# A change to a kernel

A Trainium2 kernel in Tile. Each change is traced through the code before it is run; then its result is given, and at the end why.

## The inputs

From the reference program:

~~~python
D_MODEL = 1024
BATCH = 1
SEQ = 128
DEPTH = 2
DEC_BATCH = 1
DEC_SEQ = 256
PAST_LEN = 128
GRID_W = 64
HEAD_DIM = 64
D_MIX = D_MODEL
GROUP_W = D_MIX // 4
H_A = GROUP_W // HEAD_DIM
H_B = GROUP_W // HEAD_DIM
KV_B = H_B // 2
H_C = GROUP_W // HEAD_DIM
KV_C = H_C // 2
D_HY = GROUP_W
HY_ORDER = 2
HY_IN = (HY_ORDER + 1) * D_HY
SHORT_CONV = 3
FILTER_EMB = 33
FILTER_FW = 64
HY_FAST_DECAY = 0.3
HY_SLOW_DECAY = 1.5
HY_TARGET = 0.01
D_FF = 256 * ((8 * D_MODEL // 3 + 255) // 256)
N_MOD = 9
MLSTM_CHUNK = 64
Q_BLOCK = 128
WINDOW = 128
ROPE_BASE = 10000.0
EPS = 1e-6
IN_SIZES = (GROUP_W, GROUP_W, GROUP_W, GROUP_W, 2 * H_A, 2 * H_A,
            GROUP_W, KV_B * HEAD_DIM, KV_B * HEAD_DIM,
            GROUP_W, KV_C * HEAD_DIM, KV_C * HEAD_DIM,
            HY_IN)
N_IN = sum(IN_SIZES)
F32 = jnp.float32
kernel_name = 'hybrid_diffusion_trunk_step'
_first_inputs = setup_inputs
_narrow_inputs = setup_inputs
~~~

The reference program's inputs, by name, type and shape:

~~~text
x_prompt: float32 [1, 128, 1024]
x_sample: float32 [1, 256, 1024]
state_mlstm_C: float32 [1, 2, 2, 4, 64, 64]
state_mlstm_n: float32 [1, 2, 2, 4, 64]
state_mlstm_m: float32 [1, 2, 2, 4]
cache_gattn_k: float32 [1, 2, 128, 2, 64]
cache_gattn_v: float32 [1, 2, 128, 2, 64]
cache_swa_k: float32 [1, 2, 128, 2, 64]
cache_swa_v: float32 [1, 2, 128, 2, 64]
c: float32 [1, 1024]
c_ctx: float32 [1024]
w_ada: float32 [2, 1024, 9216]
b_ada: float32 [2, 9216]
g_ff1: float32 [2, 1024]
w1_gate: float32 [2, 1024, 2816]
w1_up: float32 [2, 1024, 2816]
w1_down: float32 [2, 2816, 1024]
g_mix: float32 [2, 1024]
w_in: float32 [2, 1024, 2832]
b_gates: float32 [2, 16]
g_mlstm: float32 [2, 256]
g_qnorm: float32 [2, 64]
g_knorm: float32 [2, 64]
sinks: float32 [2, 4]
conv_w: float32 [2, 3, 768]
conv_b: float32 [2, 768]
filt_w1: float32 [2, 33, 64]
filt_b1: float32 [2, 64]
filt_w2: float32 [2, 64, 64]
filt_b2: float32 [2, 64]
filt_w3: float32 [2, 64, 256]
filt_b3: float32 [2, 256]
filt_freq: float32 [2, 64]
hyena_bias: float32 [2, 256]
w_out: float32 [2, 1024, 1024]
g_ff2: float32 [2, 1024]
w2_gate: float32 [2, 1024, 2816]
w2_up: float32 [2, 1024, 2816]
w2_down: float32 [2, 2816, 1024]
g_final: float32 [1024]
~~~

## The kernel

This version passes the check below. Parts that the changes do not touch are left out, as marked.

~~~python
import math
from contextlib import ExitStack
import numpy as np
import concourse.bass as bass
import concourse.tile as tile
from concourse import mybir
from concourse._compat import with_exitstack
F32 = mybir.dt.float32
F32R = mybir.dt.float32r
BF16 = mybir.dt.bfloat16
I32 = mybir.dt.int32
AF = mybir.ActivationFunctionType
ALU = mybir.AluOpType
AX = mybir.AxisListType
P = 128
DM = 1024
KD = DM // P
NP_, NS = 128, 256
NT = NP_ + NS
DEPTH = 2
DFF = 2816
KF = DFF // P
NIN = 2832
HD = 64
EPS = 1e-6
NEG = -1.0e30
CW = 256
KC = 4
WCH = KC * CW
NMOD = 9
MAGIC = 12582912.0
STREAMS = ((0, NP_), (NP_, NS))
C_AQ, C_AK, C_AV, C_AO, C_AI, C_BQ, C_BK, C_CQ, C_CK, C_DU = 0, 256, 512, 768, 1024, 1040, 1296, 1552, 1808, 2064
# ... lines 34 to 83 left out
def trunk_kernel(ctx: ExitStack, tc: tile.TileContext, I: dict, C: dict, O: list):
    nc = tc.nc
    V, S, G, T = nc.vector, nc.scalar, nc.gpsimd, nc.tensor
    const = ctx.enter_context(tc.tile_pool(name="const", bufs=1))
    xp = ctx.enter_context(tc.tile_pool(name="xp", bufs=1))
    wst = ctx.enter_context(tc.tile_pool(name="wst", bufs=4))
    whi = ctx.enter_context(tc.tile_pool(name="whi", bufs=4))
    wlo = ctx.enter_context(tc.tile_pool(name="wlo", bufs=4))
    hx = ctx.enter_context(tc.tile_pool(name="hx", bufs=1))
    sm = ctx.enter_context(tc.tile_pool(name="sm", bufs=2))
    pmm = ctx.enter_context(tc.tile_pool(name="pmm", bufs=4, space=bass.MemoryType.PSUM))
    psm = ctx.enter_context(tc.tile_pool(name="psm", bufs=4, space=bass.MemoryType.PSUM))
    dram = ctx.enter_context(tc.tile_pool(name="dram", bufs=1, space=bass.MemoryType.DRAM))
    def mm(name):
        return pmm.tile([P, 512], F32, tag="mm", name=name)
    def small(name):
        return psm.tile([P, 512], F32, tag="sm", name=name)
    def bc(ap, shape):
        return ap.to_broadcast(shape)
    def cload(name, shape, src, pool=None, eng=None):
        t = (pool or const).tile(shape, F32, name=name)
        (eng or nc.gpsimd).dma_start(out=t, in_=src)
        return t
    XC = NT + 2
    def wide(i):
        return hx.tile([P, KD, XC], F32R, tag=f"w{i}", name=f"wide{i}")
    def flat(i, n):
        return hx.tile([P, KD * XC], F32, tag=f"w{i}", name=f"flat{i}")[:, :n]
    rows, ctile = {}, {}
    def columns(name, loads):
        vrow = sm.tile([P, P], F32, tag="vrow", bufs=2, name="vrow" + name)
# ... lines 115 to 119 left out
        def finish(pin=lambda ins: ins):
            t = const.tile([P, r0], F32, name="cols" + name)
            pv = small("pv" + name)
            pin(T.transpose(pv[:, :r0], vrow[:r0, :], ident[:r0, :r0]))
            pin(S.copy(t, pv[:, :r0]))
            ctile[name] = t
        return finish
    def col(name, i=0, n=1):
        g, r = rows[name]
        return ctile[g][:, r + i:r + i + n]
    def row128(ap):
        return ap.rearrange("l (k p) -> (l k) p", p=P)
# ... lines 132 to 137 left out
    ones = const.tile([P, P], F32, name="ones")
    V.memset(ones, 1.0)
    sc = const.tile([P, KD, 2], F32, name="sc")
    xt = xp.tile([P, KD, NT], F32, name="xt")
    x = [xt[:, k, :] for k in range(KD)]
    badd = const.tile([P, DEPTH, 72], F32, name="badd")
    bmul = const.tile([P, DEPTH, 72], F32, name="bmul")
    G.memset(bmul, 1.0)
    def ada_bias(l):
        S.copy(badd[:, l, :], col(f"b_ada{l}", 0, 72))
        for i in range(3):
            p0 = (3 * i + 1) * KD
            S.activation(out=badd[:, l, p0:p0 + KD], in_=badd[:, l, p0:p0 + KD], func=AF.Identity, bias=1.0)
    def ada_gain(g, i):
        p0 = (3 * i + 1) * KD
        S.copy(bmul[:, :, p0:p0 + KD], col(g, 0, 16).rearrange("p (l k) -> p l k", l=DEPTH))
        if i != 1:
            G.memset(bmul[:, :, p0 + KD:p0 + 2 * KD], 0.5)
    def residual_in(acc, sqs):
        cols_c()
        S.activation(out=sc[:, :, 0], in_=col("c_ctx", 0, 8), func=AF.Silu)
        S.activation(out=sc[:, :, 1], in_=col("c", 0, 8), func=AF.Silu)
# ... lines 160 to 173 left out
    def rsqrt(a, shape, tag):
        y = sm.tile(shape, F32, tag=tag + "y", name=tag + "y")
        t = sm.tile(shape, F32, tag=tag + "t", name=tag + "t")
        ai, yi = a.bitcast(I32), y.bitcast(I32)
        V.tensor_scalar(out=yi, in0=ai, scalar1=1, scalar2=None, op0=ALU.logical_shift_right)
        V.tensor_scalar(out=yi, in0=yi, scalar1=-1.0, scalar2=float(0x5F3759DF), op0=ALU.mult, op1=ALU.add)
        for _ in range(3):
            V.tensor_tensor(out=t, in0=a, in1=y, op=ALU.mult)
            V.scalar_tensor_tensor(out=t, in0=t, scalar=-0.5, in1=y, op0=ALU.mult, op1=ALU.mult)
            V.scalar_tensor_tensor(out=y, in0=t, scalar=1.5, in1=y, op0=ALU.add, op1=ALU.mult)
        return y
    def weights(src, nk, ncol, name):
        return weights_split(weights_load(src, nk, ncol, name), nk, ncol, name)
    def weights_load(src, nk, ncol, name):
        n = nk * ncol
        st = wst.tile([P, WCH], F32, tag="wst", name="st_" + name)
        nc.sync.dma_start(out=st[:, :n].rearrange("p (k f) -> p k f", k=nk), in_=src.rearrange("(k p) f -> p k f", p=P))
        return st
    split_ins = []
    def weights_split(st, nk, ncol, name):
        n = nk * ncol
        hi = whi.tile([P, WCH], F32R, tag="whi", name="hi_" + name)
        lo = wlo.tile([P, WCH], F32R, tag="wlo", name="lo_" + name)
        split_ins[:] = [S.copy(hi[:, :n], st[:, :n]),
                        V.tensor_tensor(out=lo[:, :n], in0=st[:, :n], in1=hi[:, :n].bitcast(F32), op=ALU.subtract)]
        return (hi[:, :n].rearrange("p (k f) -> p k f", k=nk), lo[:, :n].rearrange("p (k f) -> p k f", k=nk))
    def prod3(out, lh, ll, rh, rl, start, stop):
        T.matmul(out, lhsT=lh, rhs=rh, start=start, stop=False)
        T.matmul(out, lhsT=lh, rhs=rl, start=False, stop=False)
        T.matmul(out, lhsT=ll, rhs=rh, start=False, stop=stop)
    def split(src, hi, lo):
        S.copy(hi, src)
        V.tensor_tensor(out=lo, in0=src, in1=hi.bitcast(F32), op=ALU.subtract)
    mod = const.tile([P, DEPTH, 72, 2], F32, name="mod")
    junk = const.tile([P, P], F32, name="junk")
    def mcol(l, part, s, k):
        return mod[:, l, part * KD + k, s:s + 1]
    def ada_load(w, l, kt, n):
        nc.sync.dma_start(out=w, in_=I["w_ada"][l][:, kt * P:(kt + n) * P].rearrange("(k p) f -> p k f", p=P))
    def ada_finish(l, kt, n, sums):
        mp = mod[:, l, kt:kt + n, :]
        V.tensor_tensor(out=mp, in0=sums.rearrange("p (k s) -> p k s", s=2), in1=bc(badd[:, l, kt:kt + n].unsqueeze(2), [P, n, 2]), op=ALU.add)
        V.tensor_tensor(out=mp, in0=mp, in1=bc(bmul[:, l, kt:kt + n].unsqueeze(2), [P, n, 2]), op=ALU.mult)
    def ada_product(acc, w, n, k):
        for s in range(2):
            if k == 0:
                V.tensor_scalar(out=acc[:, s, :n * P], in0=w[:, 0, :], scalar1=sc[:, 0, s:s + 1], scalar2=None, op0=ALU.mult)
            else:
                V.scalar_tensor_tensor(out=acc[:, s, :n * P], in0=w[:, k, :], scalar=sc[:, k, s:s + 1], in1=acc[:, s, :n * P], op0=ALU.mult, op1=ALU.add)
    def ada_acc():
        return sm.tile([P, 2, 3 * P], F32, tag="adacc", bufs=2, name="adacc")
    def ada_reduce(acc, l, kt, n):
        pm = sm.tile([P, 6], F32, tag="adasum", bufs=2, name="adasum")
        for s in range(2):
            pt = small(f"ada{l}_{kt}")
            for m in range(n):
                T.transpose(pt[:, m * P:(m + 1) * P], acc[:, s, m * P:(m + 1) * P], ident)
            for m in range(n):
                S.activation(out=junk, in_=pt[:, m * P:(m + 1) * P], func=AF.Identity, accum_out=pm[:, 2 * m + s:2 * m + s + 1])
        ada_finish(l, kt, n, pm[:, :2 * n])
    def ada_steps(l, kt, n, stage):
        w = stage(n)
        ada_load(w, l, kt, n)
        yield True
        acc = ada_acc()
        for k in range(KD):
            ada_product(acc, w, n, k)
            if k < KD - 1:
                yield True
        ada_reduce(acc, l, kt, n)
    def stager(pair):
        turn = [0]
        def stage(n):
            turn[0] ^= 1
            return flat(2 * pair + turn[0], KD * n * P).rearrange("p (k f) -> p k f", k=KD)
        return stage
    def small_stage(n):
        return wst.tile([P, WCH], F32, tag="wst", name="wada").rearrange("p (k f) -> p k f", k=KD)
    class Filler:
        def __init__(self, units, stage):
            self.units, self.stage, self.run, self.credit = list(units), stage, [], 0.0
        def start(self):
            if self.units:
                g = ada_steps(*self.units.pop(0), self.stage)
                next(g)
                self.run.append(g)
        def __call__(self, steps):
            self.credit += steps
            while self.credit >= 1.0 and (self.run or self.units):
                self.credit -= 1.0
                while len(self.run) < 2 and self.units:
                    self.start()
                if next(self.run[0], None) is None:
                    self.run.pop(0)
        def begin(self):
            for _ in range(2):
                if len(self.run) < 2:
                    self.start()
        def drain(self):
            while self.run or self.units:
                self(1.0)
    class Norm:
        def __init__(self, name, l=0, sh=0, scl=0, early=True, pair=0):
            self.name, self.l, self.sh, self.scl, self.early, self.pair = name, l, sh, scl, early, pair
            self.acc = sm.tile([P, NT], F32, tag="sqacc", bufs=1, name="acc" + name)
        def prep(self, k):
            if k == 0 and self.early:
                self.xh, self.xl = wide(2 * self.pair), wide(2 * self.pair + 1)
            if k == 0:
                S.activation(out=self.acc, in_=x[k], func=AF.Square)
            else:
                sq = sm.tile([P, NT], F32, tag="nt", bufs=3, name="sq")
                S.activation(out=sq, in_=x[k], func=AF.Square)
                V.tensor_tensor(out=self.acc, in0=self.acc, in1=sq, op=ALU.add)
            if self.early:
                t = sm.tile([P, NT], F32, tag="nt", bufs=3, name="nt")
                for s, (t0, n) in enumerate(STREAMS):
                    S.activation(out=t[:, t0:t0 + n], in_=x[k][:, t0:t0 + n], func=AF.Identity, scale=mcol(self.l, self.scl, s, k))
                split(t, self.xh[:, k, :NT], self.xl[:, k, :NT])
        def rstd(self):
            return self.rms_root(self.rms_sum())
        def rms_sum(self):
            st = small("st" + self.name)
            for b in range(3):
                tb = slice(b * P, (b + 1) * P)
                T.matmul(st[:, b:b + 1], lhsT=self.acc[:, tb], rhs=ones[:, 0:1], start=True, stop=True)
            return st
        def rms_root(self, st):
            ms = sm.tile([P, 3], F32, tag="ms", name="ms")
            V.tensor_scalar(out=ms, in0=st[:, 0:3], scalar1=1.0 / DM, scalar2=EPS, op0=ALU.mult, op1=ALU.add)
            return rsqrt(ms, [P, 3], "nr")
        def shift_cols(self):
            b = mod[:, self.l, self.sh * KD:(self.sh + 1) * KD, :]
            split(b, self.xh[:, :, NT:XC], self.xl[:, :, NT:XC])
        def rbcast(self, r=None):
            r = r or self.rstd()
            dg = sm.tile([P, 3, P], F32, tag="dg", bufs=1, name="dg")
            V.tensor_tensor(out=dg, in0=bc(ident.unsqueeze(1), [P, 3, P]), in1=bc(r.unsqueeze(2), [P, 3, P]), op=ALU.mult)
            rb = small("rb" + self.name)
            T.matmul(rb[:, :NT], lhsT=ones, rhs=dg.rearrange("p b t -> p (b t)"), start=True, stop=True)
            self.r = sm.tile([P, NT], F32, tag="rbs", bufs=1, name="rbs")
            S.copy(self.r, rb[:, :NT])
        def alloc_h(self):
            th, tl = wide(2 - 2 * self.pair), wide(3 - 2 * self.pair)
            self.hh = [th[:, k, :NT] for k in range(KD)]
            self.hl = [tl[:, k, :NT] for k in range(KD)]
        def apply(self):
            self.alloc_h()
            for k in range(KD):
                self.apply_k(k)
        def apply_k(self, k):
            t = sm.tile([P, NT], F32, tag="nt", bufs=3, name="nt")
            for s, (t0, n) in enumerate(STREAMS):
                tb, shift = slice(t0, t0 + n), mcol(self.l, self.sh, s, k)
                if k % 2:
                    if s == 0:
                        V.tensor_tensor(out=t, in0=x[k], in1=self.r, op=ALU.mult)
                    S.activation(out=t[:, tb], in_=t[:, tb], func=AF.Identity, scale=mcol(self.l, self.scl, s, k), bias=shift)
                    if s == 1:
                        split(t, self.hh[k], self.hl[k])
                    continue
                V.scalar_tensor_tensor(out=t[:, tb], in0=x[k][:, tb], scalar=mcol(self.l, self.scl, s, k), in1=self.r[:, tb], op0=ALU.mult, op1=ALU.mult)
                S.activation(out=self.hh[k][:, tb], in_=t[:, tb], func=AF.Identity, bias=shift)
                V.scalar_tensor_tensor(out=self.hl[k][:, tb], in0=t[:, tb], scalar=shift, in1=self.hh[k][:, tb].bitcast(F32), op0=ALU.add, op1=ALU.subtract)
    def resid(k, ps, l, part):
        for s, (t0, n) in enumerate(STREAMS):
            V.scalar_tensor_tensor(out=x[k][:, t0:t0 + n], in0=ps[:, t0:t0 + n], scalar=mcol(l, part, s, k),
                                   in1=x[k][:, t0:t0 + n], op0=ALU.mult, op1=ALU.add)
    SPLIT = 12
    def ffn(l, wg, wu, wd, gate, name, nm, nxt, units, mid=None, last=None, pre=None):
        with ExitStack() as pools:
            ht = pools.enter_context(tc.tile_pool(name="ht" + name, bufs=2, reuse_waits="tile"))
            ah, al = [], []
            def hid_tiles(i, f0, f1):
                hid = pools.enter_context(tc.tile_pool(name=f"hid{i}{name}", bufs=1, reuse_waits="tile"))
                for f in range(f0, f1):
                    for q, ts in (("h", ah), ("l", al)):
                        ts.append(hid.tile([P, NT], F32R, name=f"a{q}{f}"))
            hid_tiles(0, 0, SPLIT)
            up = Filler(units[0], stager(nm.pair))
            dn = Filler(units[1], stager(1 - nm.pair))
            ru = 8.0 * len(units[0]) / (4 * (KF // 2 - 1)) * 1.03
            rd = 8.0 * len(units[1]) / 24 * 1.03
            if nm.early:
                nm.shift_cols()
            ahead = {}
            def gate_up(j, kc):
                if (j, kc) not in ahead:
                    ahead[j, kc] = {q: weights(w_ap[l][kc * P:(kc + KC) * P, j * CW:(j + 1) * CW], KC, CW, f"{q}{name}{j}_{kc}")
                                    for q, w_ap in (("g", wg), ("u", wu))}
                return ahead[j, kc]
            joined = {}
            def join(p, m):
                sg, su, bt = ht.tile([P, NT], F32, tag="sg", name="sg"), ht.tile([P, NT], F32, tag="su", name="su"), ht.tile([P, 2, 2], F32, tag="bt", name="bt")
                for i, (q, t) in enumerate((("g", sg), ("u", su))):
                    S.copy(bt[:, i, :], p[q][m][:, NT:XC])
                    V.tensor_tensor(out=t, in0=p[q][m][:, :NT], in1=nm.r, op=ALU.mult)
                joined[m] = sg, su, bt
            for j in range(KF // 2):
                early = j == 0 and nm.early
                p = pre if j == 0 and pre else {"g": [mm(f"pg{m}") for m in range(2)], "u": [mm(f"pu{m}") for m in range(2)]}
                for kc in range(0, KD, KC) if p is not pre else ():
                    w = gate_up(j, kc)
                    if j > 0:
                        up(2 * ru)
                        if mid and kc:
                            mid(j, 0)
                    if early and kc == 0:
                        order = [(k, m, q) for m in range(2) for k in range(KC) for q in "gu"]
                    elif j == 1:
                        order = [(k, m, q) for m in range(2) for k in range(KC) for q in "gu"]
                    else:
                        order = [(k, m, q) for m in range(2) for q in "gu" for k in range(KC)]
                    if early and kc > 0:
                        rr = nm.rstd()
                    for i, (k, m, q) in enumerate(order):
                        kk = kc + k
                        lh, ll = w[q][0][:, k, m * P:(m + 1) * P], w[q][1][:, k, m * P:(m + 1) * P]
# ... lines 392 to 411 left out
                for m in range(2):
                    f = 2 * j + m
                    if early:
                        sg, su, bt = joined[m]
                        for s, (t0, n) in enumerate(STREAMS):
                            S.activation(out=sg[:, t0:t0 + n], in_=sg[:, t0:t0 + n], func=AF.Silu, bias=bt[:, 0, s:s + 1])
                            V.scalar_tensor_tensor(out=sg[:, t0:t0 + n], in0=su[:, t0:t0 + n], scalar=bt[:, 1, s:s + 1], in1=sg[:, t0:t0 + n],
                                                   op0=ALU.add, op1=ALU.mult)
                    else:
                        sg = ht.tile([P, NT], F32, tag="sg", name="sg")
                        S.activation(out=sg, in_=p["g"][m][:, :NT], func=AF.Silu)
                        V.tensor_tensor(out=sg, in0=sg, in1=p["u"][m][:, :NT], op=ALU.mult)
                    split(sg, ah[f], al[f])
                if mid:
                    mid(j, 1)
                if j == 0:
                    up.begin()
                if j == SPLIT // 2 - 1:
                    hid_tiles(1, SPLIT, KF)
            up.drain()
            dn.begin()
            for cp in range(4):
                pd = [mm(f"pd{m}") for m in range(2)]
                for k0 in range(0, KF, KC):
                    nk = min(KC, KF - k0)
                    w = weights(wd[l][k0 * P:(k0 + nk) * P, cp * CW:(cp + 1) * CW], nk, CW, f"d{name}{cp}_{k0}")
                    for m in range(2):
                        for k in range(nk):
                            prod3(pd[m][:, :NT], w[0][:, k, m * P:(m + 1) * P], w[1][:, k, m * P:(m + 1) * P], ah[k0 + k], al[k0 + k],
                                  k0 + k == 0, k0 + k == KF - 1)
                    dn(rd)
                for m in range(2):
# ... lines 444 to 448 left out
    HPARTS = ((0, 128, (0,), ((0, 96),)), (1, 256, (1, 2), ((0, 128), (128, 64))))
    Hd = {}
    def load_dft(pool):
        return {128: cload("dftf128", [P, 1, 192], C["dftf128"].unsqueeze(1), pool),
                256: cload("dftf256", [P, 2, 384], C["dftf256"].rearrange("(b p) f -> p b f", p=P), pool)}
    def forward_dft(ps, dftf, L, f0, fn, rhs, blks, nch):
        nf = 3 * L // 4
        for ri in range(2):
            for j, b in enumerate(blks):
                T.matmul(ps[:fn, ri * nch:(ri + 1) * nch], lhsT=dftf[L][:, j, ri * nf + f0:ri * nf + f0 + fn], rhs=rhs[:, b, :],
                         start=(j == 0), stop=(j == len(blks) - 1))
    def hyena_filters(fp):
        cols_f = columns("f", [("filt_b2", I["filt_b2"].rearrange("l f -> (l f)").unsqueeze(0), 1, nc.gpsimd),
# ... lines 462 to 464 left out
        w1 = fp.tile([34, DEPTH, 64], F32, name="fw1")
# ... lines 466 to 469 left out
        fb3 = fp.tile([P, DEPTH, 256], F32, name="fb3")
# ... lines 471 to 475 left out
        LIM = float(np.nextafter(np.float32(math.pi), np.float32(0)))
        I2PI = float(1.0 / (2.0 * math.pi))
        def ftile(name):
            return fp.tile([P, NT], F32, tag=name, name=name)
        def turns(s, fr, tag):
            kf = ftile("fk")
            V.tensor_scalar(out=kf, in0=s, scalar1=fr, scalar2=I2PI, op0=ALU.mult, op1=ALU.mult)
            V.tensor_scalar(out=kf, in0=kf, scalar1=MAGIC, scalar2=None, op0=ALU.add)
            V.tensor_scalar(out=kf, in0=kf, scalar1=MAGIC, scalar2=None, op0=ALU.subtract)
            return kf
        def mac(a, t, sca):
            V.scalar_tensor_tensor(out=a, in0=t, scalar=sca, in1=a, op0=ALU.mult, op1=ALU.add)
        def sine(a, tag):
            z = ftile("fz")
            V.tensor_scalar(out=a, in0=a, scalar1=-LIM, scalar2=LIM, op0=ALU.max, op1=ALU.min)
            S.activation(out=z, in_=a, func=AF.Sin)
            return z
        yield
        cols_f(tc.keep_in_program_order)
        fr = col("filt_freq")
        def coarse(t, shape, magic, name):
            c = fp.tile(shape, F32, name=name + "c")
            f = fp.tile(shape, F32, name=name + "f")
            tc.keep_in_program_order(V.tensor_scalar(out=c, in0=t, scalar1=magic, scalar2=None, op0=ALU.add))
            V.tensor_scalar(out=c, in0=c, scalar1=magic, scalar2=None, op0=ALU.subtract)
            V.tensor_tensor(out=f, in0=t, in1=c, op=ALU.subtract)
            return c, f
# ... lines 503 to 513 left out
        V.tensor_tensor(out=s1, in0=sA, in1=sB, op=ALU.add)
# ... lines 515 to 517 left out
        V.tensor_scalar(out=arg, in0=a1, scalar1=frc, scalar2=None, op0=ALU.mult)
# ... lines 519 to 531 left out
        V.tensor_scalar(out=s2, in0=ps2[:, :NT], scalar1=col("filt_b2"), scalar2=None, op0=ALU.add)
        V.tensor_scalar(out=arg2, in0=s2, scalar1=fr, scalar2=None, op0=ALU.mult)
# ... lines 534 to 538 left out
        for l in range(DEPTH):
            r = slice(l * 64, (l + 1) * 64)
            hb = fp.tile([P, 3, 256], F32, tag="hb", name=f"hb{l}")
# ... lines 542 to 546 left out
            for si, L, blks, nft in HPARTS:
                for f0, fn in nft:
# ... lines 549 to 551 left out
                    H = fp.tile([P, 512], F32, tag="Hst", bufs=1, name=f"H{l}_{si}_{f0}")
                    S.copy(H[:fn], ph[:fn, :])
                    hd = dram.tile([fn, 512], F32, name=f"Hd{l}_{si}_{f0}")
                    nc.gpsimd.dma_start(out=hd, in_=H[:fn])
                    Hd[l, si, f0] = hd
    def mixer_constants():
        K = {}
        wmask32 = sm.tile([P, 2 * P], F32, tag="nt", bufs=3, name="wmask32")
        nc.gpsimd.dma_start(out=wmask32, in_=C["wmask"])
        K["wmask"] = const.tile([P, 2 * P], BF16, name="wmask")
        tc.keep_in_program_order(S.copy(K["wmask"], wmask32))
        K["ident16"] = const.tile([P, P], BF16, name="ident16")
        tc.keep_in_program_order(S.copy(K["ident16"], ident))
        for nm_, ap, shape in (("gq", I["g_qnorm"], [P, DEPTH, HD]), ("gk", I["g_knorm"], [P, DEPTH, HD]),
                               ("sinks", I["sinks"], [P, DEPTH, 4])):
            K[nm_] = const.tile(shape, F32, name=nm_)
            nc.gpsimd.dma_start(out=K[nm_], in_=ap.partition_broadcast(P))
        tc.keep_in_program_order(V.tensor_scalar(out=K["gq"], in0=K["gq"], scalar1=0.125, scalar2=None, op0=ALU.mult))
        K["nsinks"] = const.tile([P, DEPTH, 4], F32, name="nsinks")
        tc.keep_in_program_order(V.tensor_scalar(out=K["nsinks"], in0=K["sinks"], scalar1=-1.0, scalar2=None, op0=ALU.mult))
        for nm_ in ("bi", "bf", "m0r"):
            K[nm_] = const.tile([GR, DEPTH], F32, name=nm_)
# ... lines 574 to 578 left out
    GB = 32
    GR = GB + 4
    def mixer(l, K, nm, nxt, fill):
        win_l = I["w_in"][l]
        mxs = ExitStack()
        mx = mxs.enter_context(tc.tile_pool(name=f"mx{l}", bufs=1, reuse_waits="tile"))
        am = mxs.enter_context(tc.tile_pool(name=f"at{l}", bufs=1, reuse_waits="tile"))
        mes = ExitStack()
        ml = mes.enter_context(tc.tile_pool(name=f"ml{l}", bufs=1, reuse_waits="tile"))
        nm.shift_cols()
        gsml = ml.tile([P, 256], F32, name="gsml")
# ... lines 590 to 592 left out
        def tok_major(ps, c0, name):
            for kc in range(0, KD, 2):
                w = weights(win_l[kc * P:(kc + 2) * P, c0:c0 + 512], 2, 512, f"{name}{kc}")
                fill(6)
                for b in range(3):
                    tb = slice(b * P, (b + 1) * P)
                    for k in range(2):
                        kk = kc + k
                        T.matmul(ps[b], lhsT=hh[kk][:, tb], rhs=w[0][:, k, :], start=(kk == 0), stop=False)
                        T.matmul(ps[b], lhsT=hl[kk][:, tb], rhs=w[0][:, k, :], start=False, stop=False)
                        T.matmul(ps[b], lhsT=hh[kk][:, tb], rhs=w[1][:, k, :], start=False, stop=(kk == KD - 1))
        def head_rstd(src, nh, tag):
            ms = sm.tile([P, 3, nh], F32, tag=tag + "ms", bufs=1, name=tag + "ms")
            for b in range(3):
                sq = am.tile([P, 384], F32, tag="rt", bufs=2, name="hsq")
                S.activation(out=sq[:, :nh * HD], in_=src(b), func=AF.Square)
                V.tensor_reduce(out=ms[:, b, :], in_=sq[:, :nh * HD].rearrange("p (h d) -> p h d", h=nh), axis=AX.X, op=ALU.add)
            V.tensor_scalar(out=ms, in0=ms, scalar1=1.0 / HD, scalar2=EPS, op0=ALU.mult, op1=ALU.add)
            return rsqrt(ms, [P, 3, nh], tag)
        def to_cat(src, k0):
            for m in range(2):
                p = small("pcat")
                for b in range(3):
                    T.transpose(p[:, b * P:(b + 1) * P], src[:, b, m * P:(m + 1) * P], ident)
                split(p[:, :NT], ch[:, k0 + m, :], cl[:, k0 + m, :])
        qk = ml.tile([P, 4, NT], F32, name="qk")
        pq = []
        for i, c0 in enumerate((C_AQ, C_AK)):
            p = [mm(f"pqk{m}") for m in range(2)]
            for kc in range(0, KD, KC):
# ... lines 623 to 636 left out
        def qk_scaled():
            for i in range(4):
                c = 1.0 if i < 2 else 0.125
                bt = ml.tile([P, 2], F32, tag="qbt", bufs=2, name="qbt")
                S.mul(bt, pq[i][:, NT:XC], c)
                V.tensor_tensor(out=qk[:, i, :], in0=pq[i][:, :NT], in1=nm.r, op=ALU.mult)
                for s, (t0, n) in enumerate(STREAMS):
                    S.activation(out=qk[:, i, t0:t0 + n], in_=qk[:, i, t0:t0 + n], func=AF.Identity, bias=bt[:, s:s + 1], scale=c)
        gw = mx.tile([P, KD, 16], F32, name="gw")
        nc.sync.dma_start(out=gw, in_=win_l[:, C_AI:C_AI + 16].rearrange("(k p) f -> p k f", p=P))
        gpad = wst.tile([P, WCH], F32, tag="wst", name="gpad")
# ... lines 648 to 654 left out
        def grow(tag):
            return ml.tile([GR, NT], F32, tag=tag, bufs=1 if tag == "ga" else 2, name="g" + tag)
        fg, la, Br, ar, Mr = (grow(t) for t in ("E", "E", "nb", "ga", "nb"))
        S.copy(fg, pg[64:64 + GR, :NT])
        V.tensor_scalar(out=fg, in0=fg, scalar1=K["bf"][:, l:l + 1], scalar2=None, op0=ALU.add)
        V.scalar_tensor_tensor(out=la, in0=fg, scalar=-1.0, in1=fg, op0=ALU.mult, op1=ALU.min)
        S.activation(out=la, in_=la, func=AF.Exp)
        S.activation(out=la, in_=la, func=AF.Ln, bias=1.0)
        V.scalar_tensor_tensor(out=fg, in0=fg, scalar=0.0, in1=la, op0=ALU.min, op1=ALU.subtract)
        def scan(o, i, inits, **ops):
            for r in (slice(0, GB), slice(GB, GR)):
                for (t0, n), init in zip(STREAMS, inits):
                    f = lambda t: t[r, t0:t0 + n] if r.start == 0 else t[r, t0:t0 + n][:, ::-1]
                    one = lambda: bc(ones[r, 0:1], [r.stop - r.start, n])
                    V.tensor_tensor_scan(out=f(o), data0=f(i) if o is Mr else one(), data1=f(i), initial=init if isinstance(init, float) else init[r], **ops)
        scan(Br, fg, (0.0, 0.0), op0=ALU.mult, op1=ALU.add)
        V.scalar_tensor_tensor(out=ar, in0=pg[0:GR, :NT], scalar=K["bi"][:, l:l + 1], in1=Br, op0=ALU.add, op1=ALU.subtract)
        scan(Mr, ar, (0.0, K["m0r"][:, l:l + 1]), op0=ALU.max, op1=ALU.max)
        mrd = dram.tile([8, NT], F32, name=f"mrd{l}")
        for d in range(2):
            nc.gpsimd.dma_start(out=mrd[d * 4:d * 4 + 4, :], in_=Mr[d * GB:d * GB + 4, :])
        mt, wr = grow("E"), grow("E")
        V.tensor_tensor(out=mt, in0=Mr, in1=Br, op=ALU.add)
        for d, t in ((0, NP_ - 1), (1, 0)):
            nc.gpsimd.dma_start(out=O[4][0, l, d].rearrange("(h o) -> h o", o=1), in_=mt[d * GB:d * GB + 4, t:t + 1], allow_slow_non_contiguous=True)
        S.activation(out=mt, in_=mt, func=AF.Exp, scale=-1.0)
        S.activation(out=wr, in_=Mr, func=AF.Exp, scale=-1.0, bias=K["m0r"][:, l:l + 1])
        pr = small("prow")
        for i, t in enumerate((ar, mt, wr)):
            for b in range(3):
                T.transpose(pr[:, (3 * i + b) * GR:(3 * i + b + 1) * GR], t[:, b * P:(b + 1) * P], ident[:GR, :GR])
        gt = mx.tile([P, 3, 3, 8], F32, name="gt")
        prv = pr[:, 0:9 * GR].rearrange("p (i b g) -> p i b g", i=3, b=3)
        for d in range(2):
            for i in range(3):
                S.copy(gt[:, i, :, d * 4:d * 4 + 4], prv[:, i, :, d * GB:d * GB + 4])
        at, emt, wi = gt[:, 0], gt[:, 1], gt[:, 2, 1:3]
        pvo = [mm(f"pvo{b}") for b in range(3)]
        tok_major(pvo, C_AV, f"avo{l}")
        va = ml.tile([P, 3, 4, HD + 1], F32, name="va")
        so = ml.tile([P, 3, 256], F32, name="so")
        G.memset(va[:, :, :, HD:HD + 1], 1.0)
        for b in range(3):
            S.copy(va[:, b, :, 0:HD], pvo[b][:, 0:256].rearrange("p (h d) -> p h d", h=4))
        for b in range(3):
            S.activation(out=so[:, b, :], in_=pvo[b][:, 256:512], func=AF.Sigmoid)
        V.tensor_tensor(out=so, in0=so, in1=bc(gsml.unsqueeze(1), [P, 3, 256]), op=ALU.mult)
        Cn = ml.tile([P, 2, 2, HD + 1], F32, name="Cn")
# ... lines 703 to 709 left out
        scP = ml.tile([P, 4, P], F32, name="scP")
        for par in range(2):
            pP = small("pP")
            r = slice(par * 64, par * 64 + 64)
            for c in range(2):
                T.matmul(pP[:, c * P:(c + 1) * P], lhsT=qk[r, 2 + c, 0:NP_], rhs=qk[r, c, 0:NP_], start=True, stop=True)
            S.copy(scP[:, par::2, :], pP[:, 0:256].rearrange("p (h t) -> p h t", h=2))
        kS = ml.tile([P, 4, HD], F32, name="kS")
        pk = small("pk")
        for m in range(2):
            T.transpose(pk[:, m * P:(m + 1) * P], qk[:, 2 + m, 0:NP_], ident)
        S.copy(kS, pk[:, 0:256].rearrange("p (h d) -> p h d", h=4))
        kw = ml.tile([P, 2, 4, HD], F32, name="kw")
        hs = ml.tile([P, 3, 256], F32, name="hs")
        for h in range(4):
# ... lines 725 to 730 left out
            for d in range(2):
                g = d * 4 + h
                nb = ml.tile([P, NT], F32, tag="nb", bufs=2, name="nb")
                nc.gpsimd.dma_start(out=nb, in_=mrd[g].partition_broadcast(P))
                E = ml.tile([P, 512], F32, tag="E", bufs=2, name="E")
                a = lambda b: at[:, b, g:g + 1]
                tsw = nb[:, NP_:NT].rearrange("p (b t) -> p b t", b=2)[:, ::-1, :]
                md = cmask[:, 128:256] if d == 0 else cmask[:, 256:384]
                def diff(o, i, bias, mask):
                    V.scalar_tensor_tensor(out=o, in0=i, scalar=bias, in1=mask, op0=ALU.subtract, op1=ALU.add)
                two = lambda ap: ap.rearrange("p (b t) -> p b t", b=2)
                diff(E[:, 0:128], nb[:, 0:NP_], a(0), md)
                if d == 0:
                    diff(two(E[:, 128:384]), tsw, a(1), two(cmask[:, 0:256]))
                    diff(E[:, 384:512], nb[:, 256:384], a(2), md)
                else:
                    diff(E[:, 128:256], nb[:, 128:256], a(1), md)
                    diff(two(E[:, 256:512]), tsw, a(2), two(cmask[:, 256:512]))
                S.activation(out=E, in_=E, func=AF.Exp, scale=-1.0)
                V.tensor_scalar(out=kw[:, d, h, :], in0=kS[:, h, :], scalar1=E[:, 127:128] if d == 0 else E[:, 0:1], scalar2=None, op0=ALU.mult)
                V.tensor_tensor(out=E[:, 0:128], in0=scP[:, h, :], in1=E[:, 0:128], op=ALU.mult)
# ... lines 752 to 754 left out
                for b in range(3):
                    for i, (sb, off) in enumerate(terms[b]):
                        T.matmul(po[:, b * 65:(b + 1) * 65], lhsT=E[:, off:off + P], rhs=va[:, sb, h, :], start=(i == 0), stop=(i == len(terms[b]) - 1))
                for b in range(1, 3):
                    T.matmul(po[:, (b + 2) * 65:(b + 3) * 65], lhsT=qk[r, c, b * P:(b + 1) * P], rhs=Cn[r, d, c, :], start=True, stop=True)
                num = ml.tile([P, 3, HD + 1], F32, tag="num", bufs=2, name="num")
# ... lines 761 to 764 left out
                den = ml.tile([P, 3], F32, tag="den", bufs=2, name="den")
# ... lines 766 to 775 left out
        V.tensor_tensor(out=so, in0=so, in1=hs, op=ALU.mult)
        V.tensor_tensor(out=hs.rearrange("p b (h d) -> p (b h) d", h=4), in0=so.rearrange("p b (h d) -> p (b h) d", h=4),
                        in1=bc(rh.rearrange("p b h -> p (b h)").unsqueeze(2), [P, 12, HD]), op=ALU.mult)
        to_cat(hs, 0)
        for d in range(2):
# ... lines 781 to 783 left out
            cs = ml.tile([HD, 4, HD + 1], F32, tag="cs", name="cs")
# ... lines 785 to 787 left out
        def attention(grp):
# ... lines 789 to 791 left out
            kc = am.tile([P, 2 * HD], F32, tag="kc", name="kc")
            vc = am.tile([P, 2, HD], F32, tag="vc" + grp, name="vc")
# ... lines 794 to 796 left out
            raw = [am.tile([P, 384], F32, tag="raw", bufs=3, name="raw") for b in range(3)]
            vt = am.tile([P, 3, 2, HD], F32, tag="vt" + grp, name="vt")
            for b in range(3):
                S.copy(raw[b], pa[b][:, 0:384])
                S.copy(vt[:, b], pa[b][:, 384:512].rearrange("p (h d) -> p h d", h=2))
            ko, vo = (5, 6) if isB else (7, 8)
            nc.gpsimd.dma_start(out=O[vo][0, l], in_=vt[:, 0])
            qT = am.tile([P, 3, NT], F32, tag="qT" + grp, name="qT")
            kcT = am.tile([P, P], F32, tag="kcT" + grp, name="kcT")
            pkc = small("pkc")
            T.transpose(pkc[:, :P], kc, ident)
            S.copy(kcT, pkc[:, :P])
            if isB:
                rr = head_rstd(lambda b: raw[b], 6, "qn")
            for b in (1, 2, 0):
                hat = am.tile([P, 6, HD], F32, tag="hat", bufs=2, name="hat")
# ... lines 813 to 820 left out
                else:
                    S.mul(qv, rq, 0.125)
                    S.copy(hat[:, 4:6, :], rk)
                if b == 0:
                    nc.gpsimd.dma_start(out=O[ko][0, l], in_=hat[:, 4:6, :])
                else:
                    cosb = rope[:, b - 1, 0:1, :]
                    sinb = rope[:, b - 1, 1, :].rearrange("p (a h f) -> p a h f", a=2, h=2)
                    t = am.tile([P, 6, HD], F32, tag="rt", bufs=2, name="rt")
# ... lines 830 to 836 left out
                for j in range(3):
                    T.transpose(p[:, j * P:(j + 1) * P], hat[:, 2 * j:2 * j + 2, :].rearrange("p h d -> p (h d)"), ident)
                S.copy(qT[:, :, b * P:(b + 1) * P], p[:, :NT].rearrange("p (j t) -> p j t", j=3))
            ot = am.tile([P, 3, 256], F32, tag="ot", name="ot")
            for b in (1, 2, 0):
                nk = 1 if b == 0 else 3
                n = nk * P
                for h in range(4):
# ... lines 845 to 860 left out
                    st = am.tile([P, 3], F32, tag="ast", bufs=4, name="ast")
# ... lines 862 to 864 left out
                        V.tensor_tensor(out=nmx, in0=nmx, in1=K["nsinks"][:, l, h:h + 1], op=ALU.min)
                    pe = am.tile([P, NT], F32, tag="pe", bufs=2, name="pe")
                    S.activation(out=pe[:, :n], in_=s[:, :n], func=AF.Exp, bias=nmx, accum_out=den)
                    for j in range(nk):
                        T.transpose(s[:, j * P:(j + 1) * P], pe[:, j * P:(j + 1) * P], ident)
                    pts = am.tile([P, NT], F32, tag="pts", bufs=2, name="pts")
                    S.copy(pts[:, :n], s[:, :n])
                    for j in range(nk):
                        v = vt[:, 0, kv, :] if b == 0 else vc[:, kv, :] if j == 0 else vt[:, j, kv, :]
                        T.matmul(s[:, NT:NT + HD], lhsT=pts[:, j * P:(j + 1) * P], rhs=v, start=(j == 0), stop=(j == nk - 1))
                    if not isB:
                        S.activation(out=es, in_=K["sinks"][:, l, h:h + 1], func=AF.Exp, bias=nmx)
                        V.tensor_tensor(out=den, in0=den, in1=es, op=ALU.add)
                    V.reciprocal(out=den, in_=den)
                    V.tensor_scalar(out=ot[:, b, h * HD:(h + 1) * HD], in0=s[:, NT:NT + HD], scalar1=den, scalar2=None, op0=ALU.mult)
                    yield
            to_cat(ot, 2 if isB else 4)
        def weave(*gens):
            live = list(gens)
            while live:
                for g in list(live):
                    if next(g, live) is live:
                        live.remove(g)
        weave(attention("B"))
        weave(attention("C"))
        mes.close()
        hes = ExitStack()
        hy = hes.enter_context(tc.tile_pool(name=f"hy{l}", bufs=1, reuse_waits="tile"))
        dftf = load_dft(hy)
        dfti128 = cload("dfti128", [96, 256], C["dfti128"], hy)
        dfti256 = hy.tile([P, 2, 512], F32, name="dfti256")
        nc.gpsimd.dma_start(out=dfti256[:, 0, :], in_=C["dfti256"][0:P, :])
        nc.gpsimd.dma_start(out=dfti256[0:64, 1, :], in_=C["dfti256"][P:192, :])
        UW = NT + 3
        SEGS = ((0, NP_, 1), (NP_, NS, 130))
        def hyena_in(m):
# ... lines 901 to 910 left out
            for g in (1, 2, 0):
                t6 = 2 * g + m
                u = hy.tile([P, UW], F32, tag="hu", bufs=2, name="hu")
                for c in (0, 129, 386):
                    G.memset(u[:, c:c + 1], 0.0)
                for t0, n, o0 in SEGS:
                    S.copy(u[:, o0:o0 + n], ps[g][:, t0:t0 + n])
                o = hy.tile([P, UW], F32, tag=f"uc{g}", bufs=1 if g == 2 else 2, name=f"uc{g}")
                n = UW - 2
# ... lines 920 to 926 left out
        def hyena(m, uc):
            Hs = {}
            for key in ((0, 0), (1, 0), (1, 128)):
                hd = Hd[l, key[0], key[1]]
                Hs[key] = hy.tile([P, 2, P], F32, tag=f"Hs{key[0]}_{key[1]}", name="Hs")
                nc.gpsimd.dma_start(out=Hs[key][:hd.shape[0]], in_=hd.rearrange("p (r c) -> p r c", r=2)[:, :, m * P:(m + 1) * P])
            z = uc[1]
            zt = hy.tile([P, 3, P], F32, tag="zt", name="zt")
            pz = small("pz")
            for b, t0 in enumerate((1, 130, 258)):
                T.transpose(pz[:, b * P:(b + 1) * P], z[:, t0:t0 + P], ident)
            S.copy(zt, pz[:, :NT].rearrange("p (b c) -> p b c", b=3))
            yt = {}
            for si, L, blks, nft in HPARTS:
                for f0, fn in nft:
                    pX = small("pX")
                    forward_dft(pX, dftf, L, f0, fn, zt, blks, P)
                    H = Hs[si, f0]
                    X = pX[:fn, 0:256].rearrange("p (r c) -> p r c", r=2)
                    pa = hy.tile([P, 2, P], F32, tag="ha", name="ha")
                    pb = hy.tile([P, 2, P], F32, tag="hb", name="hb")
                    V.tensor_tensor(out=pa[:fn], in0=X, in1=H[:fn], op=ALU.mult)
                    V.tensor_tensor(out=pb[:fn], in0=X, in1=H[:fn, ::-1, :], op=ALU.mult)
                    Y = hy.tile([P, 2, P], F32, tag=f"Y{si}_{f0}", name="Y")
# ... lines 951 to 954 left out
            for si, L, t0, parts in ((0, 128, 0, ((0, 96, dfti128),)), (1, 256, 128, ((0, 128, dfti256[:, 0, :]), (128, 64, dfti256[:, 1, :])))):
                seq = [(f0, fn, D, ri) for f0, fn, D in parts for ri in range(2)]
                for i, (f0, fn, D, ri) in enumerate(seq):
                    T.matmul(py[:, t0:t0 + L], lhsT=yt[si, f0][:fn, ri, :], rhs=D[:fn, ri * L:(ri + 1) * L],
                             start=(i == 0), stop=(i == len(seq) - 1))
            yd = hy.tile([P, NT], F32, tag="hut", name="yd")
            for t0, n, o0 in SEGS:
# ... lines 962 to 967 left out
        for q in range(2):
            p = [mm(f"pwo{m}") for m in range(4)]
            for i, k0 in enumerate((0, 2, 4, 6)):
                w = weights(I["w_out"][l][k0 * P:(k0 + 2) * P, q * 512:(q + 1) * 512], 2, 512, f"wo{l}{q}{k0}")
                for m in range(4):
# ... lines 973 to 979 left out
        mxs.close()
    def units(l, k0, k1):
        return [(l, k, min(3, k1 - k)) for k in range(k0, k1, 3)]
    n0 = Norm("a0", 0, 0, 1, early=False)
    p0 = {"g": [mm(f"pg{m}") for m in range(2)], "u": [mm(f"pu{m}") for m in range(2)]}
    K = {}
    def start(sp):
        w0, wa = {}, {}
        def load_ada(part, cc):
            wa[part, cc] = sp.tile([P, KD, CW], F32, tag="w", name="wst0")
            ada_load(wa[part, cc], 0, part * KD + 2 * cc, 2)
        rows_ = {}
        def ada_pe(part, cc):
            pr = small("adar")
            for k in range(KD):
                T.matmul(pr[:2, :CW], lhsT=sc[:, k, :], rhs=wa[part, cc][:, k, :], start=(k == 0), stop=(k == KD - 1))
            rows_[part, cc] = sm.tile([2, CW], F32, tag="adarow", bufs=2, name="adarow")
            S.copy(rows_[part, cc], pr[:2, :CW])
        def ada_pe_finish(part, cc):
            pm = small("adat")
            for m in range(2):
                T.transpose(pm[:, 2 * m:2 * m + 2], rows_[part, cc][:, m * P:(m + 1) * P], ident[:2, :2])
            ada_finish(0, part * KD + 2 * cc, 2, pm[:, :4])
        def apply_act(cc):
            for k in (2 * cc, 2 * cc + 1):
                t = tx[:, k, :]
                for s, (t0, n) in enumerate(STREAMS):
                    S.activation(out=t[:, t0:t0 + n], in_=t[:, t0:t0 + n], func=AF.Identity, scale=mcol(0, 1, s, k), bias=mcol(0, 0, s, k))
                S.copy(n0.hh[k], t)
        def apply_lo(cc):
            for k in (2 * cc, 2 * cc + 1):
                V.tensor_tensor(out=n0.hl[k], in0=tx[:, k, :], in1=n0.hh[k].bitcast(F32), op=ALU.subtract)
        def products(cc):
            for k in (2 * cc, 2 * cc + 1):
                for m in range(2):
                    for q in "gu":
                        w = w0[q, k // KC]
                        prod3(p0[q][m][:, :NT], w[0][:, k % KC, m * P:(m + 1) * P], w[1][:, k % KC, m * P:(m + 1) * P], n0.hh[k], n0.hl[k], k == 0, k == KD - 1)
        def load_w(kc):
            for q in "gu":
                w0[q, kc] = weights_load(I["w1_gate" if q == "g" else "w1_up"][0][kc * KC * P:(kc + 1) * KC * P, 0:CW], KC, CW, f"pre{q}{kc}")
        def split_w(kc):
            for q in "gu":
                w0[q, kc] = weights_split(w0[q, kc], KC, CW, f"pre{q}{kc}")
        def gains(k0, k1):
            for k in range(k0, k1):
                V.tensor_tensor(out=tx[:, k, :], in0=x[k], in1=n0.r, op=ALU.mult)
# ... lines 1027 to 1072 left out
    with tc.tile_pool(name="start", bufs=5, reuse_waits="tile") as sp, tc.manual_schedule():
        start(sp)
    fps = ExitStack()
    filters = hyena_filters(fps.enter_context(tc.tile_pool(name="filt", bufs=1, side="right", reuse_waits="tile")))
    next(filters)
    def between(j, half):
        if j == 0:
            later()
        next(filters, None)
        if j == SPLIT // 2 - 1 and half:
            for _ in filters:
                pass
            fps.close()
    def later():
        pin = tc.keep_in_program_order
        columns("m", [("conv_w", I["conv_w"].rearrange("l j (k p) -> (l j k) p", p=P), 36, nc.gpsimd),
                      ("conv_b", row128(I["conv_b"]), 12, nc.gpsimd), ("hy_b", row128(I["hyena_bias"]), 4, nc.gpsimd),
                      ("g_mix", row128(I["g_mix"]), 16, nc.gpsimd), ("g_ff2", row128(I["g_ff2"]), 16, nc.gpsimd)])(pin)
        ada_gain("g_mix", 1)
        ada_gain("g_ff2", 2)
        columns("b1", [("b_ada1", row128(I["b_ada"][1:2]), 72, nc.gpsimd)])(pin)
        ada_bias(1)
        K.update(mixer_constants())
# ... lines 1096 to 1108 left out
    gfin = wst.tile([P, WCH], F32, tag="wst", name="gfin")
    nc.gpsimd.dma_start(out=gfin, in_=I["g_final"].unsqueeze(0).partition_broadcast(P).rearrange("p o d -> p (o d)"))
    r = nm.rstd()
    for b in range(3):
        y = wst.tile([P, WCH], F32, tag="wst", name=f"y{b}")
# ... lines 1114 to 1120 left out
_INS = ['x_prompt', 'x_sample', 'state_mlstm_C', 'state_mlstm_n', 'state_mlstm_m',
# ... lines 1122 to 1126 left out
_OUTS = [(1, 128, 1024), (1, 256, 1024), (1, 2, 2, 4, 64, 64), (1, 2, 2, 4, 64), (1, 2, 2, 4),
         (1, 2, 128, 2, 64), (1, 2, 128, 2, 64), (1, 2, 128, 2, 64), (1, 2, 128, 2, 64)]
def kernel(**inputs):
# ... lines 1130 to 1133 left out
    for name in _INS:
        a = np.ascontiguousarray(inputs[name])
        arrays[f"in_{name}_dram"] = a
        ins[name] = nc.dram_tensor(f"in_{name}_dram", a.shape, mybir.dt.from_np(a.dtype), kind="ExternalInput").ap()
    for name, a in make_constants().items():
        a = np.ascontiguousarray(a)
        arrays[f"const_{name}_dram"] = a
        consts[name] = nc.dram_tensor(f"const_{name}_dram", a.shape, mybir.dt.from_np(a.dtype), kind="ExternalInput").ap()
    for i, shape in enumerate(_OUTS):
        outs.append(nc.dram_tensor(f"out_{i}_dram", shape, F32, kind="ExternalOutput").ap())
# ... lines 1144 to 1148 left out
~~~

## The check

Each version is built for the chip and then run in the instruction-level simulator with its race detector on. The run must end, and the outputs must be finite and agree with the reference within bounds. A version can fail by a data race, a semaphore race, a deadlock, NaN or inf, wrong values, a read of memory that it has not written, or a refusal by the build. The simulator fills memory that was never written with NaN and refuses most reads of bytes that still belong to an earlier tile. Tile gives a tile its slot at its first write; tiles of one tag take their slots in the order in which the code first writes them, while other ready work may be reordered; a deadlock over slots is found when the kernel is built. The race detector takes semaphore waits and drains, with what follows from them, as order. Queue order serves between TensorE's matmuls and transposes, except in the row-tile case below; on another engine it does not order a compute instruction's write after an earlier compute instruction's read, whatever the distance. It also counts as data races, when nothing orders them, two engines on one PSUM bank and 32-partition quadrant, reads included; two matmuls from different row tiles of one tiling mode into one bank and quadrant; and two Pool instructions in which different Q7 cores both read or both write the same 16 partitions, the cores being counted from each operand's start partition. A wait on an engine's compute instruction covers its earlier compute instructions. Most reads of SBUF or PSUM bytes last written under another tensor's name are refused, padding included.

## Change 1, to the kernel above

~~~diff
--- before.py
+++ after.py
@@ -677,10 +677,11 @@
         V.tensor_tensor(out=mt, in0=Mr, in1=Br, op=ALU.add)
         for d, t in ((0, NP_ - 1), (1, 0)):
             nc.gpsimd.dma_start(out=O[4][0, l, d].rearrange("(h o) -> h o", o=1), in_=mt[d * GB:d * GB + 4, t:t + 1], allow_slow_non_contiguous=True)
-        S.activation(out=mt, in_=mt, func=AF.Exp, scale=-1.0)
+        em = grow("nb")
+        S.activation(out=em, in_=mt, func=AF.Exp, scale=-1.0)
         S.activation(out=wr, in_=Mr, func=AF.Exp, scale=-1.0, bias=K["m0r"][:, l:l + 1])
         pr = small("prow")
-        for i, t in enumerate((ar, mt, wr)):
+        for i, t in enumerate((ar, em, wr)):
             for b in range(3):
                 T.transpose(pr[:, (3 * i + b) * GR:(3 * i + b + 1) * GR], t[:, b * P:(b + 1) * P], ident[:GR, :GR])
         gt = mx.tile([P, 3, 3, 8], F32, name="gt")
@@ -885,8 +886,7 @@
                 for g in list(live):
                     if next(g, live) is live:
                         live.remove(g)
-        weave(attention("B"))
-        weave(attention("C"))
+        weave(attention("B"), attention("C"))
         mes.close()
         hes = ExitStack()
         hy = hes.enter_context(tc.tile_pool(name=f"hy{l}", bufs=1, reuse_waits="tile"))
~~~

### Trace

1. The hunks.
 - Hunk 1, lines 677–686: `em = grow("nb")` adds a [36, 384] F32 tile in pool `ml`, tag "nb", bufs 2. The Exp now writes `em` instead of overwriting `mt`, and the transposes into `prow` read `em` in place of `mt`.
 - Hunk 2, lines 885–889: `weave(attention("B"), attention("C"))` replaces two separate calls. It touches every `am` tag the groups share ("kc", "raw", "hat", "rt", "ot", "ast", "pe", "pts") and the PSUM slots of the heads.

2. Hunk 1, slots. The tag "nb" is written in the order `Br`, `Mr`, `em`, then the `nb` tiles of the head loop.
 - `em` takes the slot of `Br`. The last reader of `Br` is `V.tensor_tensor(out=mt, in0=Mr, in1=Br, op=ALU.add)`, and `em` is computed from that `mt`. The wait for that slot is therefore on work which already precedes the Exp.
 - The next `nb` (h=0, d=0) takes the slot of `Mr`, whose readers are the `mrd` DMAs, the add and the `wr` Exp. None of these needs a later "nb" tile.
 - The `nb` after it takes the slot of `em`, whose readers are three transposes into `pr`. They need only a "sm" bank. No cycle arises here.

3. Hunk 1, data. Does every byte of `em` have a writer before the transposes? The Exp writes all 36 rows and 384 columns, from an `mt` written whole by the add. The transposes read `t[:, b * P:(b + 1) * P]` over the same 36 rows. ScalarE from SBUF to SBUF in F32 is legal. The outgoing DMA of `mt` no longer has an in-place overwrite behind it, and the later E tile in that slot waits for the release of `mt`. "nb" already holds [P, NT] tiles, so its slot does not grow. This hunk closes.

4. Hunk 2, order produced by `weave`. `live` holds B and C; each pass advances B to its next yield, then C. The printed yield stands at the end of each head, inside `for b in (1, 2, 0)` and `for h in range(4)`, so each group has 12 heads. The code order is: setup B and head B0, setup C and head C0, B1, C1, and so on to B11, C11; then `to_cat` of B, then of C. Parts of `attention` are left out, but those lines cannot move the printed `to_cat(ot, ...)` ahead of its own group's heads.

5. Which tiles live across yields? `vc`, `vt`, `qT` and `kcT` carry `grp` in their tag, so each group has its own slot. `kc` is consumed by its transpose into `kcT`, and `raw` and `hat` belong to the setup before the first head. These tags can pass from B to C. The exception is `ot = am.tile([P, 3, 256], F32, tag="ot", name="ot")`: its tag has no `grp`, and `am` has bufs=1.

6. Lifetimes of `ot`. Head B0 first writes B's `ot`, taking the sole slot. It is released only after `to_cat(ot, 2)`, which reads columns from all 12 heads of B. Head C0 ends with `V.tensor_scalar(out=ot[:, b, ...], in0=s[:, NT:NT + HD], scalar1=den, ...)`, the first write of C's `ot`. That write has to wait for B's `to_cat`. By itself this is not a cycle, since B1 to B11 may be scheduled ahead of a blocked write.

7. Can B run ahead far enough? Each blocked C head still owes that final read of its `s` and `den`. The tile `st` has tag "ast", bufs=4, one per head; its three columns fit `nmx`, `den` and `es`, though the lines that bind them are left out. The score tile `s` is PSUM, as a transpose and matmul target; both PSUM pools have four buffers. First writes within a tag follow code order.
 - Trip B0: its slot frees after B writes `ot`.
 - C0 holds one slot; B1 passes; C1 holds a second; B2 passes; C2 holds a third; B3 passes; C3 holds the fourth.
 - Trip B4: no slot remains. C0 to C3 wait for `ot`, `ot` waits for B's `to_cat`, and `to_cat` waits for B4 to B11.
 The last trip, B11, is never reached. Either pool of four, "ast" or the PSUM tag of `s`, closes the cycle, so the left-out binding of one of them does not rescue it.

8. Remaining places. `mes.close()` still follows both groups. Sharing "pe" and "pts" with bufs=2 is harmless on its own, since each is consumed within its head before the `ot` write. No race appears, because Tile withholds the slot rather than overwriting it.

9. Weighing. Hunk 1 is sound. Hunk 2 makes two `ot` tiles live at once on one slot, with at most four blocked heads tolerated where eleven heads of B remain. The forecast is a slot deadlock, found when the kernel is built, on every schedule.

Verdict before the run: it deadlocks (chance of passing: 4 in 100).

### Result

The version deadlocked.

~~~text
DeadlockException: Deadlock detected!
Tile Hs_5335 (needed by I-5336, InstDMACopy from kernel.py::932) is waiting for a slot of tag 'Hs0_0' of pool 'hy0' (bufs=1); all of that tag's slots are held by Hs_5151.
Tile Hs_5337 (needed by I-5338, InstDMACopy from kernel.py::932) is waiting for a slot of tag 'Hs1_0' of pool 'hy0' (bufs=1); all of that tag's slots are held by Hs_5153.
Tile Hs_5339 (needed by I-5340, InstDMACopy from kernel.py::932) is waiting for a slot of tag 'Hs1_128' of pool 'hy0' (bufs=1); all of that tag's slots are held by Hs_5155.
Tile ot_4586 (needed by I-4608, InstTensorScalarPtr from kernel.py::880) is waiting for a slot of tag 'ot' (without tag= or offset=, a tile's tag is its name) of pool 'at0' (bufs=1); all of that tag's slots are held by ot_4414.
Tile s_4726 (needed by I-4727, InstMatmult from kernel.py::853) is waiting for a slot of tag 'sm' of pool 'psm' (bufs=4); all of that tag's slots are held by s_4587, s_4626, s_4665, s_4704.
Tile hi_wo012_5595 (needed by I-5597, InstTensorCopy from kernel.py::197) is waiting for a slot of tag 'whi' of pool 'whi' (bufs=4); all of that tag's slots are held by hi_wo002_5431, hi_wo004_5461, hi_wo006_5491, hi_wo010_5565.
Tile pwo0_5559 (needed by I-5569, InstMatmult from kernel.py::201) is waiting for a slot of tag 'mm' of pool 'pmm' (bufs=4); all of that tag's slots are held by pwo0_5395, pwo1_5396, pwo2_5397, pwo3_5398.
Tile st_ub00_0_5769 (needed by I-5770, InstDMACopy from kernel.py::190) is waiting for a slot of tag 'wst' of pool 'wst' (bufs=4); all of that tag's slots are held by st_gb00_0_5763, st_wo012_5593, st_wo014_5623, st_wo016_5653.
If the tiles on a line above must be live at the same time, raise bufs= for their tag or give some of them another tag.
  line 1144, in kernel: with tile.TileContext(nc) as tc:
~~~

## Trying a fix

Steps 5 to 7 found it: `ot_4586` waits at I-4608 for the slot of tag 'ot' held by `ot_4414`, while `s_4587`, `s_4626`, `s_4665`, `s_4704` fill 'sm' and block `s_4726`. C's `ot` needs its own slot; the finished `hs` slot in `ml` supplies one without more SBUF.

~~~diff
--- before.py
+++ after.py
@@ -839,5 +839,5 @@
                     T.transpose(p[:, j * P:(j + 1) * P], hat[:, 2 * j:2 * j + 2, :].rearrange("p h d -> p (h d)"), ident)
                 S.copy(qT[:, :, b * P:(b + 1) * P], p[:, :NT].rearrange("p (j t) -> p j t", j=3))
-            ot = am.tile([P, 3, 256], F32, tag="ot", name="ot")
+            ot = (am if isB else ml).tile([P, 3, 256], F32, tag="ot" if isB else "hs", name="ot")
             for b in (1, 2, 0):
                 nk = 1 if b == 0 else 3
~~~

C's `ot` now waits only for `to_cat(hs, 0)`, which comes earlier in the code and needs no attention head, so C's heads release their `s` tiles. The shape equals that of `hs`, so no pool grows, and `ml` closes after both groups. The new risk is a hyena tile on those bytes waiting for C's `to_cat`, which no hyena work precedes in code. Left-out setup lines could still hide a second shared tile, which weighs less. Chance of passing: 87 in 100.

The patched version passed the check.

The run confirms the separate `ot` slot, the weave and `em` together in the check; the patched version was not run on a chip. No run tested `em` alone. The patch cures the fault and keeps the whole change. Compared with a slot used by C's `ot` alone, it adds waits: C's first `ot` write waits for `to_cat(hs, 0)`, and any hyena tile on those bytes waits for C's `to_cat`. The tag `"ot" + grp` in `am` is another place, untried, at 3 KiB more per partition.

## Why change 1 failed

The settled Tile behaviour decides the case: a tile takes its slot at its first write, and the tiles of one tag are first written in code order. When two woven generators share a tag with one slot and each keeps its tile live across yields, the second's first write waits for the first's last use. That wait alone is no cycle; it becomes one when the waiting heads hold every slot of another tag that the first generator still needs, here 'sm'. Before the change, `weave(attention("B"))` finished its own `to_cat` in code order ahead of every C head, so one `ot` slot served both groups.

On a chip. The build stops while the instructions are being ordered, so no program exists and nothing reaches a chip.

The trace in hindsight. Steps 6 and 7 decided it. The message settles the doubt left in step 7: the scores `s` are in `psm`, tag 'sm', bufs=4, and that tag ran out; 'ast' is not listed as waiting.

Step 5 holds: `st`, `pe` and `pts` also lack `grp`, but in the printed lines only `ot` among the shared tags stays live across yields. Step 9 counts one blocked head too many: three blocked C heads still let B go on, and the fourth stops B4, as step 7 traced. Steps 4 and 7 rested partly on left-out lines of `attention`; step 7 named the unseen binding of `s`. The first hunk of the change stands untouched in the patched version, which agrees with steps 2 and 3 without testing that hunk alone.

To carry over. When two generators that ran one after the other are interleaved, check each shared tag whose tile stays live across a yield against its bufs, and count how many blocked steps of the second the other shared slots can hold before the first finishes.
